# A change to a kernel

A Trainium2 kernel in Tile for eight cores. Each change is traced through the code before it is run; then its result is given, and at the end why.

## The inputs

From the reference program:

~~~python
D_MODEL = 2048
BATCH = 1
SEQ = 256
DEPTH = 1
HEAD_DIM = 128
MOBA_HEADS = D_MODEL // (2 * HEAD_DIM)
MOBA_BLOCK = 256
MOBA_TOPK = 3
MOBA_Q_CHUNK = 64
DIFF_HEADS = D_MODEL // (4 * HEAD_DIM)
DIFF_V_DIM = 2 * HEAD_DIM
DIFF_Q_BLOCK = 128
ROT_DIM = HEAD_DIM // 4
ROPE_THETA = 500000.0
D_FF = 4 * D_MODEL
PLE_DIM = 256
NORM_EPS = 1e-6
MOBA_WIDTH = MOBA_HEADS * HEAD_DIM
DIFF_QK_WIDTH = DIFF_HEADS * 2 * HEAD_DIM
DIFF_V_WIDTH = DIFF_HEADS * DIFF_V_DIM
IN_WIDTH = 3 * MOBA_WIDTH + 2 * DIFF_QK_WIDTH + DIFF_V_WIDTH + 2 * D_MODEL
kernel_name = "hybrid_moba_diffattn_gated_block"
F32 = jnp.float32
_drawn_inputs = setup_float32
def setup_float32(seed: int = 0) -> dict:
    key = jax.random.key(0)
    ks = jax.random.split(key, 24)
    n = lambda k_, shape, s: jax.random.normal(k_, shape, F32) * s
    gain = lambda k_, dim: 1.0 + 0.02 * jax.random.normal(k_, (DEPTH, dim), F32)
    return {
        "x": n(ks[0], (BATCH, SEQ, D_MODEL), 1.0),
        "p": n(ks[1], (DEPTH, BATCH, SEQ, PLE_DIM), 1.0),
        "w_in": n(ks[2], (DEPTH, D_MODEL, IN_WIDTH), D_MODEL ** -0.5),
        "w_br_moba": n(ks[3], (DEPTH, MOBA_WIDTH, D_MODEL), MOBA_WIDTH ** -0.5),
        "w_br_diff": n(ks[4], (DEPTH, DIFF_V_WIDTH, D_MODEL), DIFF_V_WIDTH ** -0.5),
        "w_out": n(ks[5], (DEPTH, D_MODEL, D_MODEL), D_MODEL ** -0.5),
        "lambda_q1": n(ks[6], (DEPTH, HEAD_DIM), 0.1),
        "lambda_k1": n(ks[7], (DEPTH, HEAD_DIM), 0.1),
        "lambda_q2": n(ks[8], (DEPTH, HEAD_DIM), 0.1),
        "lambda_k2": n(ks[9], (DEPTH, HEAD_DIM), 0.1),
        "diff_subln_g": gain(ks[10], DIFF_V_DIM),
        "g_mix_pre": gain(ks[11], D_MODEL),
        "g_mix_post": gain(ks[12], D_MODEL),
        "w_up": n(ks[13], (DEPTH, D_MODEL, D_FF), D_MODEL ** -0.5),
        "w_down": n(ks[14], (DEPTH, D_FF, D_MODEL), D_FF ** -0.5),
        "g_mlp_pre": gain(ks[15], D_MODEL),
        "g_mlp_post": gain(ks[16], D_MODEL),
        "w_ple_proj": n(ks[17], (DEPTH, PLE_DIM, D_MODEL), PLE_DIM ** -0.5),
        "w_ple_gate": n(ks[18], (DEPTH, D_MODEL, D_MODEL), D_MODEL ** -0.5),
        "g_ple_pre": gain(ks[19], D_MODEL),
        "g_ple_post": gain(ks[20], D_MODEL),
    }
def setup_float32(seed=0):
    import zlib
    import numpy as np
    out = dict(_drawn_inputs(seed))
    spreads = {}
    factors = {'diff_subln_g': 4.232,
     'g_mix_post': 4.345,
     'g_mlp_pre': 13.602,
     'g_mlp_post': 19.779,
     'g_ple_pre': 34.001,
     'g_ple_post': 26.587}
    for name, (base, spread) in spreads.items():
        noise = np.random.default_rng([zlib.crc32(name.encode()), seed]).standard_normal(out[name].shape)
        drawn = base * np.exp(spread * noise) if base else spread * noise
        out[name] = __import__('jax').numpy.asarray(drawn.astype(out[name].dtype))
    for name, factor in factors.items():
        out[name] = (out[name] * factor).astype(out[name].dtype)
    return out
def setup_inputs():
    return {k: jnp.asarray(v).astype(jnp.bfloat16) for k, v in setup_float32(0).items()}
~~~

## The kernel

This version passes the check below. Lines that stand in the diff are not repeated here, as marked.

~~~python
import numpy as np
import ml_dtypes
import concourse.bass as bass
from concourse import mybir
F32 = mybir.dt.float32
BF = mybir.dt.bfloat16
ALU = mybir.AluOpType
ACTF = mybir.ActivationFunctionType
AX = mybir.AxisListType
D = 2048
EPS = 1e-6
LAMBDA_INIT = 0.8 - 0.6
SCALE = 128 ** -0.5
CORES = ("core_a", "core_b", "hbm")
def input_shard_spec():
    return {
        "w_br_moba": (None, None, CORES),
        "w_br_diff": (None, None, CORES),
        "w_out": (None, None, CORES),
        "w_up": (None, None, CORES),
        "w_down": (None, CORES, None),
        "w_ple_proj": (None, None, CORES),
        "w_ple_gate": (None, None, CORES),
    }
def _consts():
    half = 16
# ... lines 27 to 36 stand in the diff
    m = np.zeros((8, 128, 4), np.float32)
    for r in range(8):
        d = 1.0 if r >= 4 else 0.0
        m[r, :] = [d, 1 - d, d * EPS + (1 - d), d / 256.0]
    return f, b.astype(ml_dtypes.bfloat16), m
def kernel(tc, ins, outs):
    nc = tc.nc
    cf, cb, cm = _consts()
    cf_d = nc.inline_tensor(cf, name="cst_f")
    cb_d = nc.inline_tensor(cb, name="cst_b")
    cm_d = nc.inline_tensor(cm, name="cst_m")
    x, out = ins["x"][0], outs[0][0]
    groups = [list(range(8))]
    with (
        tc.sbuf_pool(name="w", bufs=1) as wp,
        tc.sbuf_pool(name="s", bufs=1) as sp,
        tc.psum_pool(name="ps", bufs=5) as pmm,
        tc.psum_pool(name="pt", bufs=3) as ptp,
    ):
        def mm_tile(shape, dt=F32):
            return pmm.tile(shape, dt, tag="mm", name="mm")
        def tp_tile(shape, dt=F32):
            return ptp.tile(shape, dt, tag="tp", name="tp")
        def st(name, shape, dt=F32):
            return sp.tile(shape, dt, name=name)
        recv = {}
# ... lines 63 to 92 stand in the diff
        for b in range(2):
            for h in range(2):
# ... lines 95 to 121 stand in the diff
                load(wg[:, kc * 8:kc * 8 + 8, s * 256:(s + 1) * 256],
# ... lines 123 to 151 stand in the diff
                nc.scalar.activation(ex[:, 0:n], ex[:, 0:n], ACTF.Exp)
                nc.scalar.activation(ex[:, 0:n], ex[:, 0:n], ACTF.Ln, bias=1.0)
                nc.scalar.activation(dst, ex[:, 0:n], ACTF.Exp, scale=-1.0)
            xT = [wp.tile([128, 16, 128], BF, name=f"xT{h}") for h in range(2)]
            rstd0, rq, rh = [], [], []
            for b in range(2):
                for h in range(2):
                    tp = tp_tile([128, 8, 128], BF)
                    for k in range(8):
                        kk = b * 8 + k
                        nc.tensor.transpose(tp[:, k], xa[h][:, kk * 128:(kk + 1) * 128], ident)
                    nc.vector.tensor_tensor(
                        out=xT[h][:, b * 8:b * 8 + 8], in0=tp[:],
                        in1=glT[:, b * 8:b * 8 + 8].unsqueeze(2).broadcast_to([128, 8, 128]), op=ALU.mult)
            for h in range(2):
                sq = wp.tile([128, D], BF, name="sqx", tag="wo")
                ss = st(f"ss0{h}", [128, 1])
                nc.scalar.activation(sq[:], xa[h][:], ACTF.Square, accum_out=ss[:])
                r = st(f"r0{h}", [128, 3])
                rsqrt(r[:, 0:1], ss[:], eps_t[:], 1.0 / D)
# ... lines 172 to 184 stand in the diff
            nc.vector.tensor_copy(out=glT2[:], in_=glp2[:])
            pr = st("pr", [128, 2])
# ... lines 187 to 242 stand in the diff
                        last = kt == h
# ... lines 244 to 275 stand in the diff
                rb = st(f"rb{h}", [128, 128])
# ... lines 277 to 299 stand in the diff
                pT = st(f"pT{h}", [128, 2, 128], BF)
                nc.vector.tensor_copy(out=pT[:], in_=tp[:])
                pp = tp_tile([128, 256])
                for k in range(2):
                    nc.tensor.matmul(pp[:], pT[:, k], wpp[:, k], start=k == 0, stop=k == 1)
# ... lines 305 to 375 stand in the diff
                for b in range(2):
                    pz = mm_tile([128, 4, 128])
                    for f in range(4):
                        ff = b * 4 + f
                        for k in range(16):
                            nc.tensor.matmul(pz[:, f].rearrange("p (r t) -> p r t", r=8), wup[ff // 2][:, k, (ff % 2) * 128:(ff % 2) * 128 + 128], u2[:, :, k % 2, k // 2], start=k == 0, stop=k == 15)
# ... lines 382 to 425 stand in the diff
                    in_=recv["f", h][:],
                )
~~~

## The check

Each version is built for the chip and then run in the instruction-level simulator with its race detector on. The run must end, and the outputs must be finite and agree with the reference within bounds. A version can fail by a data race, a semaphore race, a deadlock, NaN or inf, wrong values, a read of memory that it has not written, or a refusal by the build. The simulator fills memory that was never written with NaN and refuses most reads of bytes that still belong to an earlier tile. Tile gives a tile its slot at its first write; tiles of one tag take their slots in the order in which the code first writes them, while other ready work may be reordered; a deadlock over slots is found when the kernel is built.

## Change 1, to the kernel above

~~~diff
--- before.py
+++ after.py
@@ -27,10 +27,11 @@
     inv = 1.0 / (500000.0 ** (np.arange(half, dtype=np.float32) * 2.0 / 32))
     ang = np.arange(256, dtype=np.float32)[:, None] * inv[None, :]
     cs = np.stack([np.cos(ang), np.sin(ang)], axis=1).reshape(2, 128, 2, half)
-    f = np.zeros((128, 64 + 128), np.float32)
+    f = np.zeros((128, 64 + 128 + 16), np.float32)
     f[:, 0:64] = cs.transpose(1, 0, 2, 3).reshape(128, 64)
     p = np.arange(128)
     f[:, 64:192] = (p[:, None] // 8 == p[None, :] // 8).astype(np.float32) / D
+    f[:, 192:208] = (p[:, None] // 8 == np.arange(16)[None, :]).astype(np.float32) / D
     b = np.zeros((128, 256), np.float32)
     b[:, 0:128] = np.eye(128)
     b[:, 128:256] = np.where(p[None, :] <= p[:, None], 0.0, -1e30)
@@ -63,30 +64,36 @@
         for h in range(2):
             recv["o", h] = st(f"ro{h}", [128, 8, 2, 128], BF)
             recv["m", h] = st(f"rm{h}", [128, 8, 2, 128], BF)
-            recv["mo", h] = st(f"rmo{h}", [128, 256], BF)
+            recv["mo", h] = st(f"rmo{h}", [128, 258], BF)
             recv["u2", h] = st(f"ru2{h}", [128, 8, 2, 8, 16], BF)
             recv["ff", h] = st(f"rff{h}", [128, 8, 256], BF)
             recv["u3", h] = st(f"ru3{h}", [128, 8, 16, 16], BF)
+            recv["r", h] = st(f"rr{h}", [1, 8, 16])
             recv["e", h] = st(f"re{h}", [128, 256], BF)
             recv["f", h] = st(f"rf{h}", [128, 8, 256], BF)
         keys = list(recv)
         flow = []
-        def load(out, in_, depth=None):
+        ev = {}
+        def after(i, other):
+            tc.add_manual_dep(
+                i.ins, other.ins.name,
+                mybir.DependencyInfo(mybir.DependencyClass.Sync, mybir.DependencyReason.DATA),
+                reason="keep the DMA queues short for the exchanges")
+        def load(out, in_, depth=None, ev_=None):
             i = nc.sync.dma_start(out=out, in_=in_)
             if depth is not None and len(flow) >= depth:
-                tc.add_manual_dep(
-                    i.ins, flow[-depth].ins.name,
-                    mybir.DependencyInfo(mybir.DependencyClass.Sync, mybir.DependencyReason.DATA),
-                    reason="keep the DMA queues short for the exchanges")
+                after(i, flow[-depth])
+            if ev_ is not None:
+                after(i, ev_)
             flow.append(i)
-        def cload(out, in_):
-            nc.gpsimd.dma_start(out=out, in_=in_)
+        def kview(name):
+            return ins[name][0].rearrange("(k p) f -> p k f", p=128)
         cbt = st("cbt", [128, 256], BF)
         ident, maskb = cbt[:, 0:128], cbt[:, 128:256]
         gl = st("gl", [16, 128], BF)
         gl2 = st("gl2", [6, 128], BF)
-        cft = st("cft", [128, 192])
-        bones = cft[:, 64:192]
+        cft = st("cft", [128, 208])
+        bones, bsel = cft[:, 64:192], cft[:, 192:208]
         nc.scalar.dma_start(out=cbt[:], in_=cb_d[:, :])
         nc.scalar.dma_start(out=gl[:], in_=ins["g_mix_pre"][0].rearrange("(k p) -> k p", p=128))
         xa = [wp.tile([128, D], BF, name=f"x{h}", tag=f"x{h}") for h in range(2)]
@@ -95,27 +102,20 @@
                 load(xa[h][:, b * 1024:(b + 1) * 1024], x[h * 128:(h + 1) * 128, b * 1024:(b + 1) * 1024])
         pid = nc.sync.partition_id()
         base = nc.sync.snap(pid * 256 + (pid // 4) * 2048, min_val=0, max_val=3072 + 768)
-        cload(cft[:], cf_d[:, :])
-        cload(gl2[0:2, :], ins["diff_subln_g"][0].rearrange("(k p) -> k p", p=128))
+        nc.gpsimd.dma_start(out=cft[:], in_=cf_d[:, :])
+        nc.gpsimd.dma_start(out=gl2[0:2, :], in_=ins["diff_subln_g"][0].rearrange("(k p) -> k p", p=128))
         for i, n in enumerate(["lambda_q1", "lambda_k1", "lambda_q2", "lambda_k2"]):
-            cload(gl2[2 + i:3 + i, :], ins[n][0:1, :])
-        gt = {}
-        for n in ["g_mix_post", "g_mlp_pre", "g_mlp_post", "g_ple_pre", "g_ple_post"]:
-            gt[n] = st(n, [128, 256], BF)
-            cload(gt[n][:], ins[n][0].rearrange("(c f) -> c f", c=8).partition_broadcast(16))
-        pt = st("pt", [128, 2, 256], BF)
-        cload(pt[:], ins["p"][0, 0].rearrange("(h t) f -> t h f", h=2))
-        wpp = wp.tile([128, 2, 256], BF, name="wpp")
-        cload(wpp[:], ins["w_ple_proj"][0].rearrange("(k p) f -> p k f", p=128))
-        win = ins["w_in"][0].rearrange("(k p) f -> p k f", p=128)
+            nc.gpsimd.dma_start(out=gl2[2 + i:3 + i, :], in_=ins[n][0:1, :])
+        win = kview("w_in")
         wqkv = wp.tile([128, 16, 768], BF, name="wqkv", tag="wqkv")
-        for kc in range(4):
-            for s in range(3):
-                load(wqkv[:, kc * 4:kc * 4 + 4, s * 256:(s + 1) * 256],
-                     win[:, kc * 4:kc * 4 + 4, bass.ds(base + s * 1024, 256)])
+        for k0, k1 in ((0, 4), (4, 8), (8, 12), (12, 14), (14, 16)):
+            for s in range(2):
+                load(wqkv[:, k0:k1, s * 256:(s + 1) * 256], win[:, k0:k1, bass.ds(base + s * 1024, 256)])
         cmt = st("cmt", [128, 4])
         load(cmt[:], cm_d[bass.ds(pid, 1), :, :].rearrange("a p f -> (a p) f"))
         m_, m1_, mb_, ms_ = (cmt[:, i:i + 1] for i in range(4))
+        for k0, k1 in ((0, 8), (8, 16)):
+            load(wqkv[:, k0:k1, 512:768], win[:, k0:k1, bass.ds(base + 2048, 256)])
         wg = wp.tile([128, 16, 512], BF, name="wg", tag="wg")
         for kc in range(2):
             for s in range(2):
@@ -123,29 +123,43 @@
                      win[:, kc * 8:kc * 8 + 8, bass.ds(pid * 256 + (6144 + s * 2048), 256)])
         wbr = wp.tile([128, 2, 8, 256], BF, name="wbr", tag="wbr")
         for i, n in enumerate(["w_br_moba", "w_br_diff"]):
-            load(wbr[:, i], ins[n][0].rearrange("(k p) f -> p k f", p=128), 3)
+            load(wbr[:, i], kview(n))
         xs = []
         for h in range(2):
             t = st(f"xs{h}", [128, 256], BF)
-            load(t[:], x[bass.ds(pid * 16 + h * 128, 16), :].rearrange("t (c f) -> (t c) f", c=8), 3)
+            load(t[:], x[bass.ds(pid * 16 + h * 128, 16), :].rearrange("t (c f) -> (t c) f", c=8))
             xs.append(t)
-        with tc.collective(replica_groups=groups, shared_outs=[recv[k][:] for k in keys], sems=len(keys)) as cc:
+        gt = {}
+        for n in ["g_mix_post", "g_mlp_pre", "g_mlp_post", "g_ple_pre", "g_ple_post"]:
+            gt[n] = st(n, [128, 256], BF)
+            load(gt[n][:], ins[n][0].rearrange("(c f) -> c f", c=8).partition_broadcast(16))
+        pt = st("pt", [128, 2, 256], BF)
+        load(pt[:], ins["p"][0, 0].rearrange("(h t) f -> t h f", h=2))
+        wpp = wp.tile([128, 2, 256], BF, name="wpp")
+        load(wpp[:], kview("w_ple_proj"))
+        ET = mybir.EngineType
+        with (
+            tc.collective(replica_groups=groups, shared_outs=[recv[k][:] for k in keys], sems=len(keys)) as cc,
+            tc.manual_schedule(engines={ET.PE, ET.Activation, ET.DVE}),
+        ):
             sem = dict(zip(keys, cc.sems))
             def send(key, src, **pattern):
                 inc = cc.remote_dma_broadcast_einops(recv[key][:], src, remote_sem=sem[key], **pattern)
                 cc.wait_inc(sem[key], inc, acquire=[recv[key][:]])
+            nc.scalar.preload_act_table_set("natural_log_exp_and_others")
+            ones = st("ones", [128, 128])
+            nc.vector.memset(ones[:], 1.0)
+            eps_t = st("eps_t", [128, 1])
+            nc.vector.memset(eps_t[:], EPS)
+            coef = st("coef", [128, 2, 2])
+            nc.vector.memset(coef[:, 0, 0:1], 1.0)
             glp = tp_tile([128, 16], BF)
             nc.tensor.transpose(glp[:], gl[:], ident[0:16, 0:16])
             glT = st("glT", [128, 16])
             nc.vector.tensor_copy(out=glT[:], in_=glp[:])
-            ones = st("ones", [128, 128])
-            nc.vector.memset(ones[:], 1.0)
-            eps_t = st("eps_t", [128, 1])
-            nc.vector.memset(eps_t[:], EPS)
-            nc.scalar.preload_act_table_set("natural_log_exp_and_others")
-            def rsqrt(dst, src, bias, scale):
+            def rsqrt(dst, src, bias, scale, power=-0.5):
                 nc.scalar.activation(dst, src, ACTF.Ln, bias=bias, scale=scale)
-                nc.scalar.activation(dst, dst, ACTF.Exp, scale=-0.5)
+                return nc.scalar.activation(dst, dst, ACTF.Exp, scale=power)
             def sigmoid(dst, src, neg_scale, n):
                 ex = wp.tile([128, 512], F32, name="ex", tag="x1")
                 nc.vector.tensor_scalar(ex[:, 0:n], src, neg_scale, 43.0, ALU.mult, ALU.min)
@@ -172,13 +186,18 @@
                 nc.vector.tensor_scalar(r[:, 1:2], r[:, 0:1], SCALE, None, ALU.mult)
                 nc.vector.tensor_scalar(r[:, 2:3], r[:, 0:1], -1.0, None, ALU.mult)
                 rstd0.append(r[:, 0:1]); rq.append(r[:, 1:2]); rh.append(r[:, 2:3])
-            wo = wp.tile([128, 16, 256], BF, name="wo", tag="wo")
-            for kc in range(2):
-                load(wo[:, kc * 8:kc * 8 + 8], ins["w_out"][0].rearrange("(k p) f -> p k f", p=128)[:, kc * 8:kc * 8 + 8], 2)
-            wup = [wp.tile([128, 16, 256], BF, name=f"wup{q}") for q in range(4)]
-            for q in range(4):
-                for kc in range(2):
-                    load(wup[q][:, kc * 8:kc * 8 + 8], ins["w_up"][0].rearrange("(k p) f -> p k f", p=128)[:, kc * 8:kc * 8 + 8, q * 256:(q + 1) * 256], 2)
+            tab = []
+            for h in range(2):
+                cs = cft[:, h * 32:h * 32 + 32].rearrange("p (s f) -> p s f", s=2)
+                t = st(f"tab{h}", [128, 2, 4, 16])
+                for s in range(2):
+                    nc.vector.tensor_scalar(t[:, s, 0:2], cs[:, s:s + 1].broadcast_to([128, 2, 16]), rq[h], None, ALU.mult)
+                    nc.vector.tensor_scalar(t[:, s, 2:4], cs[:, s:s + 1].broadcast_to([128, 2, 16]), rstd0[h], None, ALU.mult)
+                tab.append(t)
+            pq = [mm_tile([128, 512]) for h in range(2)]
+            for k in range(16):
+                for h in range(2):
+                    nc.tensor.matmul(pq[h][:], xT[h][:, k], wqkv[:, k, 0:512], start=k == 0, stop=k == 15)
             glp2 = tp_tile([128, 6], BF)
             nc.tensor.transpose(glp2[:], gl2[:], ident[0:6, 0:6])
             glT2 = st("glT2", [128, 6])
@@ -187,56 +206,43 @@
             nc.vector.tensor_tensor(out=pr[:], in0=glT2[:, 2:6:2], in1=glT2[:, 3:6:2], op=ALU.mult)
             lp = tp_tile([128, 2])
             nc.tensor.matmul(lp[:], ones[:], pr[:], start=True, stop=True)
-            le = st("le", [128, 2])
-            nc.scalar.activation(le[:], lp[:], ACTF.Exp)
-            lam = st("lam", [128, 1])
-            nc.vector.scalar_tensor_tensor(lam[:], le[:, 0:1], LAMBDA_INIT, le[:, 1:2], ALU.add, ALU.subtract)
-            mlam = st("mlam", [128, 1])
-            nc.vector.tensor_tensor(out=mlam[:], in0=lam[:], in1=m_, op=ALU.mult)
-            coef = st("coef", [128, 2, 2])
-            nc.vector.memset(coef[:, 0, 0:1], 1.0)
-            nc.vector.tensor_copy(out=coef[:, 0, 1:2], in_=m_)
-            nc.vector.tensor_scalar(coef[:, 1, 0:1], mlam[:], -1.0, None, ALU.mult)
-            nc.vector.tensor_tensor(out=coef[:, 1, 1:2], in0=m1_, in1=mlam[:], op=ALU.subtract)
-            geff = st("geff", [128, 2])
-            nc.vector.tensor_scalar(geff[:], glT2[:, 0:2], 1.0 - LAMBDA_INIT, -1.0, ALU.mult, ALU.add)
-            nc.vector.tensor_scalar(geff[:], geff[:], m_, 1.0, ALU.mult, ALU.add)
-            onesm = st("onesm", [128, 128], BF)
-            nc.vector.tensor_scalar(onesm[:], ones[:], ms_, None, ALU.mult)
-            pq = [mm_tile([128, 512]) for h in range(2)]
-            pv = [mm_tile([128, 256]) for h in range(2)]
-            for k in range(16):
-                for h in range(2):
-                    nc.tensor.matmul(pq[h][:], xT[h][:, k], wqkv[:, k, 0:512], start=k == 0, stop=k == 15)
-                    nc.tensor.matmul(pv[h][:], xT[h][:, k], wqkv[:, k, 512:768], start=k == 0, stop=k == 15)
-            qkT, v = [], []
-            for h in range(2):
-                cs = cft[:, h * 32:h * 32 + 32].rearrange("p (s f) -> p s f", s=2)
-                tab = st(f"tab{h}", [128, 2, 4, 16])
-                for s in range(2):
-                    nc.vector.tensor_scalar(tab[:, s, 0:2], cs[:, s:s + 1].broadcast_to([128, 2, 16]), rq[h], None, ALU.mult)
-                    nc.vector.tensor_scalar(tab[:, s, 2:4], cs[:, s:s + 1].broadcast_to([128, 2, 16]), rstd0[h], None, ALU.mult)
-                qk = sp.tile([128, 4, 128], BF, name="qk", tag="qk")
-                nc.scalar.activation(qk[:, 0:2], pq[h][:, 0:256].rearrange("p (j d) -> p j d", j=2), ACTF.Copy, scale=rq[h])
-                nc.scalar.activation(qk[:, 2:4], pq[h][:, 256:512].rearrange("p (j d) -> p j d", j=2), ACTF.Copy, scale=rstd0[h])
+            qkT = []
+            for h in range(2):
+                qk = sp.tile([128, 4, 128], BF, name="qk", tag="qk", bufs=2)
                 x12 = pq[h][:].rearrange("p (j d) -> p j d", j=4)[:, :, 0:32].rearrange("p j (a f) -> p j a f", a=2)
                 tc_ = st(f"tc{h}", [128, 4, 2, 16])
                 ts_ = st(f"ts{h}", [128, 4, 2, 16])
-                nc.vector.tensor_tensor(out=tc_[:], in0=x12, in1=tab[:, 0].unsqueeze(2).broadcast_to([128, 4, 2, 16]), op=ALU.mult)
-                nc.vector.tensor_tensor(out=ts_[:], in0=x12, in1=tab[:, 1].unsqueeze(2).broadcast_to([128, 4, 2, 16]), op=ALU.mult)
+                nc.vector.tensor_tensor(out=tc_[:], in0=x12, in1=tab[h][:, 0].unsqueeze(2).broadcast_to([128, 4, 2, 16]), op=ALU.mult)
+                nc.vector.tensor_tensor(out=ts_[:], in0=x12, in1=tab[h][:, 1].unsqueeze(2).broadcast_to([128, 4, 2, 16]), op=ALU.mult)
+                pqv = pq[h][:].rearrange("p (j d) -> p j d", j=4)[:, :, 32:128]
+                nc.scalar.activation(qk[:, 0:2, 32:128], pqv[:, 0:2], ACTF.Copy, scale=rq[h])
+                nc.scalar.activation(qk[:, 2:4, 32:128], pqv[:, 2:4], ACTF.Copy, scale=rstd0[h])
                 nc.vector.tensor_tensor(out=qk[:, :, 0:16], in0=tc_[:, :, 0], in1=ts_[:, :, 1], op=ALU.subtract)
                 nc.vector.tensor_tensor(out=qk[:, :, 16:32], in0=tc_[:, :, 1], in1=ts_[:, :, 0], op=ALU.add)
-                vt = st(f"v{h}", [128, 256], BF)
-                nc.scalar.activation(vt[:], pv[h][:], ACTF.Copy, scale=rstd0[h])
-                v.append(vt)
                 tp = tp_tile([128, 4, 128], BF)
                 for j in range(4):
                     nc.tensor.transpose(tp[:, j], qk[:, j], ident)
                 qT = st(f"qkT{h}", [128, 4, 128], BF)
                 nc.vector.tensor_copy(out=qT[:], in_=tp[:])
                 qkT.append(qT)
-            for h in range(2):
-                nk = (h + 1) * 128
+            le = st("le", [128, 2])
+            nc.scalar.activation(le[:], lp[:], ACTF.Exp)
+            def branch_coefficients():
+                lam = st("lam", [128, 1])
+                nc.vector.scalar_tensor_tensor(lam[:], le[:, 0:1], LAMBDA_INIT, le[:, 1:2], ALU.add, ALU.subtract)
+                mlam = st("mlam", [128, 1])
+                nc.vector.tensor_tensor(out=mlam[:], in0=lam[:], in1=m_, op=ALU.mult)
+                nc.vector.tensor_copy(out=coef[:, 0, 1:2], in_=m_)
+                nc.vector.tensor_scalar(coef[:, 1, 0:1], mlam[:], -1.0, None, ALU.mult)
+                nc.vector.tensor_tensor(out=coef[:, 1, 1:2], in0=m1_, in1=mlam[:], op=ALU.subtract)
+                geff = st("geff", [128, 2])
+                nc.vector.tensor_scalar(geff[:], glT2[:, 0:2], 1.0 - LAMBDA_INIT, -1.0, ALU.mult, ALU.add)
+                nc.vector.tensor_scalar(geff[:], geff[:], m_, 1.0, ALU.mult, ALU.add)
+                onesm = st("onesm", [128, 128], BF)
+                nc.vector.tensor_scalar(onesm[:], ones[:], ms_, None, ALU.mult)
+                return geff, onesm
+            pr_, l, at, v, pos = [], [], [], [None, None], []
+            def scores(h):
                 sc = tp_tile([128, 2, 256])
                 for j in range(2):
                     for kt in range(h + 1):
@@ -244,32 +250,53 @@
                         nc.tensor.matmul(sc[:, j, kt * 128:(kt + 1) * 128], qkT[h][:, j], qkT[kt][:, 2 + j], start=True, stop=not last)
                         if last:
                             nc.tensor.matmul(sc[:, j, kt * 128:(kt + 1) * 128], ident, maskb, start=False, stop=True)
+                return sc
+            def softmax(h, sc):
+                nk = (h + 1) * 128
                 nm = st(f"nm{h}", [128, 2])
                 nc.vector.tensor_reduce(nm[:], sc[:, :, 0:nk], AX.X, ALU.max, negate=True)
-                pr_ = st(f"pr{h}", [128, 2, 256], BF)
-                l = st(f"l{h}", [128, 2])
-                for j in range(2):
-                    nc.scalar.activation(pr_[:, j, 0:nk], sc[:, j, 0:nk], ACTF.Exp, bias=nm[:, j:j + 1], accum_out=l[:, j:j + 1])
+                p_ = st(f"pr{h}", [128, 2, 256], BF)
+                l_ = st(f"l{h}", [128, 2])
+                for j in range(2):
+                    nc.scalar.activation(p_[:, j, 0:nk], sc[:, j, 0:nk], ACTF.Exp, bias=nm[:, j:j + 1], accum_out=l_[:, j:j + 1])
+                pr_.append(p_); l.append(l_)
+            def diag(h):
                 rl = st(f"rl{h}", [128, 2])
-                nc.vector.reciprocal(rl[:], l[:])
+                nc.vector.reciprocal(rl[:], l[h][:])
                 wc = st(f"wc{h}", [128, 2, 2])
                 nc.vector.tensor_tensor(out=wc[:], in0=coef[:], in1=rl[:].unsqueeze(2).broadcast_to([128, 2, 2]), op=ALU.mult)
                 dg = sp.tile([128, 2, 2, 128], BF, name="dg", tag="dg")
                 for i in range(2):
-                    for j in range(2):
-                        nc.vector.tensor_scalar(dg[:, i, j], ident, wc[:, i, j:j + 1], None, ALU.mult)
-                at = st(f"at{h}", [128, 2, 2, 128], BF)
+                    nc.vector.tensor_scalar(dg[:, i, 0], ident, wc[:, i, 0:1], None, ALU.mult)
+                    nc.scalar.activation(dg[:, i, 1], ident, ACTF.Copy, scale=wc[:, i, 1:2])
+                return dg
+            def weights_T(h, dg):
+                a = st(f"at{h}", [128, 2, 2, 128], BF)
                 for kt in range(h + 1):
                     ap_ = tp_tile([128, 2, 128])
                     for i in range(2):
-                        nc.tensor.matmul(ap_[:].rearrange("p a b -> p (a b)"), pr_[:, i, kt * 128:(kt + 1) * 128], dg[:, i].rearrange("p a b -> p (a b)"), start=i == 0, stop=i == 1)
-                    nc.vector.tensor_copy(out=at[:, kt], in_=ap_[:])
+                        nc.tensor.matmul(ap_[:].rearrange("p a b -> p (a b)"), pr_[h][:, i, kt * 128:(kt + 1) * 128], dg[:, i].rearrange("p a b -> p (a b)"), start=i == 0, stop=i == 1)
+                    if kt == 0:
+                        nc.vector.tensor_copy(out=a[:, kt], in_=ap_[:])
+                    else:
+                        nc.scalar.copy(a[:, kt], ap_[:])
+                at.append(a)
+            pv = [mm_tile([128, 256]) for h in range(2)]
+            def v_proj(h, k0, k1):
+                for k in range(k0, k1):
+                    nc.tensor.matmul(pv[h][:], xT[h][:, k], wqkv[:, k, 512:768], start=k == 0, stop=k == 15)
+            def v_evac(h):
+                v[h] = st(f"v{h}", [128, 256], BF)
+                nc.vector.tensor_scalar(v[h][:], pv[h][:], rstd0[h], None, ALU.mult)
+            def head_out(h):
                 po = tp_tile([128, 2, 128])
                 for j in range(2):
                     for kt in range(h + 1):
-                        nc.tensor.matmul(po[:, j], v[kt][:, j * 128:(j + 1) * 128], at[:, kt, j], start=kt == 0, stop=kt == h)
+                        nc.tensor.matmul(po[:, j], v[kt][:, j * 128:(j + 1) * 128], at[h][:, kt, j], start=kt == 0, stop=kt == h)
                 so = st(f"so{h}", [128, 2, 128], BF)
                 nc.scalar.activation(so[:], po[:], ACTF.Square)
+                return po, so
+            def head_norm(h, po, so):
                 pss = tp_tile([128, 128])
                 for j in range(2):
                     nc.tensor.matmul(pss[:], onesm[:], so[:, j], start=j == 0, stop=j == 1)
@@ -277,23 +304,72 @@
                 rsqrt(rb[:], pss[:], mb_, 1.0)
                 ot = st(f"ot{h}", [128, 2, 128], BF)
                 for j in range(2):
-                    nc.vector.scalar_tensor_tensor(ot[:, j], po[:, j], geff[:, j:j + 1], rb[:], ALU.mult, ALU.mult)
+                    ev["o", h] = nc.vector.scalar_tensor_tensor(ot[:, j], po[:, j], geff[:, j:j + 1], rb[:], ALU.mult, ALU.mult)
                 send(("o", h), ot[:], repeat="R p j t -> S p R j t")
+            pgs = [mm_tile([128, 512]) for h in range(2)]
+            def gate_proj(h, k0, k1):
+                for k in range(k0, k1):
+                    nc.tensor.matmul(pgs[h][:], xT[h][:, k], wg[:, k], start=k == 0, stop=k == 15)
             gT = []
-            for h in range(2):
-                pg = mm_tile([128, 512])
-                for k in range(16):
-                    nc.tensor.matmul(pg[:], xT[h][:, k], wg[:, k], start=k == 0, stop=k == 15)
+            def gate_T(h):
                 th = sp.tile([128, 4, 128], BF, name="th", tag="th")
-                sigmoid(th[:].rearrange("p a b -> p (a b)"), pg[:], rh[h], 512)
+                sigmoid(th[:].rearrange("p a b -> p (a b)"), pgs[h][:], rh[h], 512)
                 tp = tp_tile([128, 4, 128], BF)
                 for j in range(4):
                     nc.tensor.transpose(tp[:, j], th[:, j], ident)
                 g_ = st(f"gT{h}", [128, 4, 128], BF)
                 nc.vector.tensor_copy(out=g_[:], in_=tp[:])
                 gT.append(g_)
+            def branches(h):
+                py = mm_tile([128, 2, 2, 128])
+                o = recv["o", h]
+                mx = st(f"mx{h}", [128, 2, 128], BF)
+                for j in range(2):
+                    for i in range(2):
+                        for k in range(8):
+                            nc.tensor.matmul(py[:, j, i], wbr[:, i, k, j * 128:(j + 1) * 128], o[:, i * 4 + k // 2, k % 2], start=k == 0, stop=k == 7)
+                for j in range(2):
+                    ta = sp.tile([128, 2, 128], F32, name="ta", tag="ta", bufs=2)
+                    nc.vector.tensor_tensor(out=ta[:], in0=py[:, j], in1=gT[h][:, j:4:2], op=ALU.mult)
+                    ev["m", h] = nc.vector.tensor_tensor(out=mx[:, j], in0=ta[:, 0], in1=ta[:, 1], op=ALU.add)
+                send(("m", h), mx[:], repeat="R p j t -> S p R j t")
+            sc0 = scores(0)
+            softmax(0, sc0)
+            sc1 = scores(1)
+            v_proj(0, 0, 16)
+            geff, onesm = branch_coefficients()
+            softmax(1, sc1)
+            dg = diag(0)
+            v_evac(0)
+            weights_T(0, dg)
+            v_proj(1, 0, 8)
+            po0, so0 = head_out(0)
+            v_proj(1, 8, 16)
+            dg = diag(1)
+            v_evac(1)
+            weights_T(1, dg)
+            head_norm(0, po0, so0)
+            gate_proj(0, 0, 4)
+            po1, so1 = head_out(1)
+            gate_proj(0, 4, 8)
+            head_norm(1, po1, so1)
+            gate_proj(0, 8, 16)
+            gate_proj(1, 0, 8)
+            gate_T(0)
+            branches(0)
+            gate_proj(1, 8, 16)
+            gate_T(1)
+            branches(1)
+            wo = wp.tile([128, 16, 256], BF, name="wo", tag="wo")
+            for kc in range(2):
+                load(wo[:, kc * 8:kc * 8 + 8], kview("w_out")[:, kc * 8:kc * 8 + 8], ev_=ev["o", 1])
+            wup = [wp.tile([128, 16, 256], BF, name=f"wup{q}") for q in range(4)]
+            def load_up(q, ev_):
+                for kc in range(2):
+                    load(wup[q][:, kc * 8:kc * 8 + 8], kview("w_up")[:, kc * 8:kc * 8 + 8, q * 256:(q + 1) * 256], 2, ev_)
+            load_up(0, ev["m", 1])
             ph = []
-            for h in range(2):
+            def ple_proj(h):
                 tp = tp_tile([128, 2, 128], BF)
                 for k in range(2):
                     nc.tensor.transpose(tp[:, k], pt[:, h, k * 128:(k + 1) * 128], ident)
@@ -305,71 +381,84 @@
                 t = st(f"ph{h}", [128, 256])
                 nc.scalar.activation(t[:], pp[:], ACTF.Copy)
                 ph.append(t)
-            for h in range(2):
-                py = [mm_tile([128, 2, 128]) for i in range(2)]
-                o = recv["o", h]
-                for i in range(2):
-                    for j in range(2):
-                        for k in range(8):
-                            nc.tensor.matmul(py[i][:, j], wbr[:, i, k, j * 128:(j + 1) * 128], o[:, i * 4 + k // 2, k % 2], start=k == 0, stop=k == 7)
-                ta = sp.tile([128, 2, 128], F32, name="ta", tag="ta")
-                tb = sp.tile([128, 2, 128], F32, name="tb", tag="tb")
-                mx = st(f"mx{h}", [128, 2, 128], BF)
-                nc.vector.tensor_tensor(out=ta[:], in0=py[0][:], in1=gT[h][:, 0:2], op=ALU.mult)
-                nc.vector.tensor_tensor(out=tb[:], in0=py[1][:], in1=gT[h][:, 2:4], op=ALU.mult)
-                nc.vector.tensor_tensor(out=mx[:], in0=ta[:], in1=tb[:], op=ALU.add)
-                send(("m", h), mx[:], repeat="R p j t -> S p R j t")
-            for h in range(2):
+            xg2 = []
+            for h in range(2):
+                t = sp.tile([128, 256], F32, name=f"xg{h}", tag=f"at{h}")
+                nc.gpsimd.tensor_tensor(out=t[:], in0=xs[h][:], in1=gt["g_mlp_pre"][:], op=ALU.mult)
+                xg2.append(t)
+            def sumsq(name, src, scale=1.0):
+                sq = sp.tile([128, 256], BF, name="sqj", tag="sqj", bufs=2)
+                ss = st(name, [128, 1])
+                nc.scalar.activation(sq[:], src, ACTF.Square, scale=scale, accum_out=ss[:])
+                return ss
+            def rnorm(name, ss, power=-0.5):
+                pb = tp_tile([128, 1])
+                nc.tensor.matmul(pb[:], bones, ss, start=True, stop=True)
+                r = st(name, [128, 1])
+                rsqrt(r[:], pb[:], eps_t[:], 1.0, power)
+                return r
+            def send_T(key, u, jct):
+                tp = tp_tile([128, 2, 128], BF)
+                for j in range(2):
+                    nc.tensor.transpose(tp[:, j], u[:, j], ident)
+                uT = st(f"{key[0]}T{key[1]}", [128, 256], BF)
+                if jct:
+                    o_ = uT[:].rearrange("p (j c t) -> p j c t", j=2, c=8)
+                else:
+                    o_ = uT[:].rearrange("p (t c j) -> p j c t", j=2, c=8)
+                ev[key] = nc.vector.tensor_copy(out=o_, in_=tp[:].rearrange("p j (t c) -> p j c t", c=8))
+                if jct:
+                    send(key, uT[:].rearrange("p (j c t) -> p j c t", j=2, c=8), repeat="R p j c t -> S p R j c t")
+                else:
+                    send(key, uT[:].rearrange("p (t k) -> p t k", t=16), repeat="R p t k -> S p R t k")
+            h1, hg4, r2sq, h2 = [], [], [], []
+            def out_proj(h):
                 po = mm_tile([128, 256])
                 for k in range(16):
                     nc.tensor.matmul(po[:], recv["m", h][:, k // 2, k % 2], wo[:, k], start=k == 0, stop=k == 15)
-                mo = st(f"mo{h}", [128, 256], BF)
-                nc.vector.tensor_copy(out=mo[:], in_=po[:])
+                mo = st(f"mo{h}", [128, 258], BF)
+                nc.vector.tensor_copy(out=mo[:, 0:256], in_=po[:])
+                sq = sp.tile([128, 256], BF, name="sqj", tag="sqj", bufs=2)
+                ev["mo", h] = nc.scalar.activation(sq[:], po[:], ACTF.Square, accum_out=mo[:, 256:258].bitcast(F32))
                 send(("mo", h), mo[:], rearrange="R (S t) f -> S (t R) f")
-            def rstd_of(name, src):
-                sq = sp.tile([128, 256], BF, name="sqj", tag="sqj", bufs=2)
-                ss = st(name + "s", [128, 1])
-                nc.scalar.activation(sq[:], src, ACTF.Square, accum_out=ss[:])
-                pb = tp_tile([128, 1])
-                nc.tensor.matmul(pb[:], bones, ss[:], start=True, stop=True)
-                r = st(name + "r", [128, 1])
-                rsqrt(r[:], pb[:], eps_t[:], 1.0)
-                return r
-            def add_norm(name, src, g, res):
-                r = rstd_of(name, src)
-                t = sp.tile([128, 256], F32, name="nt", tag="nt", bufs=2)
-                nc.vector.scalar_tensor_tensor(t[:], src, r[:], gt[g][:], ALU.mult, ALU.mult)
-                hh = st(name + "h", [128, 256])
-                nc.vector.tensor_tensor(out=hh[:], in0=t[:], in1=res, op=ALU.add)
-                return hh
-            def norm_T(name, hh, g, order):
-                r = rstd_of(name, hh[:])
+            def mix_norm(h):
+                mo = recv["mo", h]
+                r1 = rnorm(f"r1{h}", mo[:, 256:258].bitcast(F32))
+                a = sp.tile([128, 256], F32, name=f"na{h}", tag="ta", bufs=2)
+                b = sp.tile([128, 256], F32, name=f"nb{h}", tag="nb", bufs=2)
+                nc.vector.tensor_tensor(out=a[:], in0=mo[:, 0:256], in1=gt["g_mix_post"][:], op=ALU.mult)
+                nc.vector.tensor_tensor(out=b[:], in0=a[:], in1=gt["g_mlp_pre"][:], op=ALU.mult)
                 u = sp.tile([128, 2, 128], BF, name="nu", tag="nu", bufs=2)
-                nc.vector.scalar_tensor_tensor(u[:].rearrange("p a b -> p (a b)"), hh[:], r[:], gt[g][:], ALU.mult, ALU.mult)
-                tp = tp_tile([128, 2, 128], BF)
-                for j in range(2):
-                    nc.tensor.transpose(tp[:, j], u[:, j], ident)
-                uT = st(name + "T", [128, 256], BF)
-                if order == "jct":
-                    o_ = uT[:].rearrange("p (j c t) -> p j c t", j=2, c=8)
-                else:
-                    o_ = uT[:].rearrange("p (t c j) -> p j c t", j=2, c=8)
-                nc.vector.tensor_copy(out=o_, in_=tp[:].rearrange("p j (t c) -> p j c t", c=8))
-                return uT
-            h1 = []
-            for h in range(2):
-                hh = add_norm(f"n1{h}", recv["mo", h][:], "g_mix_post", xs[h][:])
+                nc.vector.scalar_tensor_tensor(u[:].rearrange("p a b -> p (a b)"), b[:], r1[:], xg2[h][:], ALU.mult, ALU.add)
+                send_T(("u2", h), u, True)
+                hh = sp.tile([128, 256], F32, name=f"h1{h}", tag=f"gT{h}")
+                nc.vector.scalar_tensor_tensor(hh[:], a[:], r1[:], xs[h][:], ALU.mult, ALU.add)
                 h1.append(hh)
-                uT = norm_T(f"n2{h}", hh, "g_mlp_pre", "jct")
-                send(("u2", h), uT[:].rearrange("p (j c t) -> p j c t", j=2, c=8), repeat="R p j c t -> S p R j c t")
+            def mix_norm_rest(h):
+                ss = sumsq(f"s2{h}", h1[h][:])
+                r2sq.append(rnorm(f"r2{h}", ss[:], -1.0))
+                t = sp.tile([128, 256], F32, name=f"hg{h}", tag=f"pr{h}")
+                nc.gpsimd.tensor_tensor(out=t[:], in0=h1[h][:], in1=gt["g_ple_pre"][:], op=ALU.mult)
+                hg4.append(t)
+            out_proj(0)
+            ple_proj(0)
+            out_proj(1)
+            load_up(1, ev["mo", 1])
+            ple_proj(1)
+            mix_norm(0)
+            mix_norm(1)
+            mix_norm_rest(0)
+            mix_norm_rest(1)
+            load_up(2, ev["u2", 0])
+            load_up(3, ev["u2", 1])
             wdnA = wp.tile([128, 6, D], BF, name="wdnA", tag="wqkv")
             wdnB = wp.tile([128, 2, D], BF, name="wdnB", tag="wbr")
             wdn = [wdnA[:, f] if f < 6 else wdnB[:, f - 6] for f in range(8)]
             for kc in range(8):
-                load(wdn[kc], ins["w_down"][0].rearrange("(k p) f -> p k f", p=128)[:, kc], 2)
+                load(wdn[kc], kview("w_down")[:, kc], 4)
             wpg = wp.tile([128, 16, 256], BF, name="wpg", tag="wg")
             for kc in range(2):
-                load(wpg[:, kc * 8:kc * 8 + 8], ins["w_ple_gate"][0].rearrange("(k p) f -> p k f", p=128)[:, kc * 8:kc * 8 + 8], 2)
+                load(wpg[:, kc * 8:kc * 8 + 8], kview("w_ple_gate")[:, kc * 8:kc * 8 + 8], 4)
             aT = [st(f"aT{h}", [128, 8, 128], BF) for h in range(2)]
             for h in range(2):
                 u2 = recv["u2", h]
@@ -382,44 +471,85 @@
                     rz = sp.tile([128, 4, 128], BF, name="rz", tag="rz", bufs=2)
                     nc.scalar.activation(rz[:], pz[:], ACTF.Relu)
                     nc.vector.tensor_tensor(out=aT[h][:, b * 4:b * 4 + 4], in0=pz[:], in1=rz[:], op=ALU.mult)
-            for h in range(2):
-                fo = wp.tile([128, 4, 512], BF, name=f"fo{h}", tag=f"x{h}")
-                for n in range(4):
-                    pd = mm_tile([128, 512])
-                    for f in range(8):
-                        nc.tensor.matmul(pd[:], aT[h][:, f], wdn[f][:, n * 512:(n + 1) * 512], start=f == 0, stop=f == 7)
-                    if n % 2:
-                        nc.vector.tensor_copy(out=fo[:, n], in_=pd[:])
-                    else:
-                        nc.scalar.copy(fo[:, n], pd[:])
-                send(("ff", h), fo[:].rearrange("p n f -> p (n f)"), rearrange="R (S t) (c f) -> S (t c) R f", sizes={"c": 8})
-            h2 = []
-            for h in range(2):
+            fo = [wp.tile([128, 4, 512], BF, name=f"fo{h}", tag=f"x{h}") for h in range(2)]
+            def down(h, n):
+                pd = mm_tile([128, 512])
+                for f in range(8):
+                    nc.tensor.matmul(pd[:], aT[h][:, f], wdn[f][:, n * 512:(n + 1) * 512], start=f == 0, stop=f == 7)
+                if n % 2:
+                    nc.vector.tensor_copy(out=fo[h][:, n], in_=pd[:])
+                else:
+                    nc.scalar.copy(fo[h][:, n], pd[:])
+                if n == 3:
+                    send(("ff", h), fo[h][:].rearrange("p n f -> p (n f)"), rearrange="R (S t) (c f) -> S (t c) R f", sizes={"c": 8})
+            mid = {}
+            def mlp_norm_a(h):
                 pf = mm_tile([128, 256])
                 for r in range(8):
                     nc.tensor.matmul(pf[:], ident, recv["ff", h][:, r], start=r == 0, stop=r == 7)
-                hh = add_norm(f"n3{h}", pf[:], "g_mlp_post", h1[h][:])
+                ss = sumsq(f"s3{h}", pf[:], r2sq[h][:])
+                a = sp.tile([128, 256], F32, name=f"na{h}", tag="ta", bufs=2)
+                b = sp.tile([128, 256], F32, name=f"nb{h}", tag="nb", bufs=2)
+                nc.vector.scalar_tensor_tensor(a[:], pf[:], r2sq[h][:], gt["g_mlp_post"][:], ALU.mult, ALU.mult)
+                nc.vector.tensor_tensor(out=b[:], in0=a[:], in1=gt["g_ple_pre"][:], op=ALU.mult)
+                mid[h] = (ss, a, b)
+            def mlp_norm_b(h):
+                ss, a, b = mid[h]
+                r3 = rnorm(f"r3{h}", ss[:])
+                u = sp.tile([128, 2, 128], BF, name="nu", tag="nu", bufs=2)
+                nc.vector.scalar_tensor_tensor(u[:].rearrange("p a b -> p (a b)"), b[:], r3[:], hg4[h][:], ALU.mult, ALU.add)
+                hh = sp.tile([128, 256], F32, name=f"h2{h}", tag=f"qkT{h}")
+                nc.vector.scalar_tensor_tensor(hh[:], a[:], r3[:], h1[h][:], ALU.mult, ALU.add)
+                send_T(("u3", h), u, False)
                 h2.append(hh)
-                uT = norm_T(f"n4{h}", hh, "g_ple_pre", "tcj")
-                send(("u3", h), uT[:].rearrange("p (t k) -> p t k", t=16), repeat="R p t k -> S p R t k")
-            for h in range(2):
+                mid[h] = sumsq(f"s4{h}", hh[:])
+            def mlp_norm_c(h):
+                pb = tp_tile([1, 16])
+                nc.tensor.matmul(pb[:], mid[h][:], bsel, start=True, stop=True)
+                r = st(f"r4{h}", [1, 16])
+                rsqrt(r[:], pb[:], eps_t[0:1, :], 1.0)
+                send(("r", h), r[:], repeat="R p t -> S p R t")
+            mones = st("mones", [1, 1])
+            nc.gpsimd.memset(mones[:], -1.0)
+            def ple_gate(h):
                 u3 = recv["u3", h]
                 pg = mm_tile([128, 256])
                 for k in range(16):
                     nc.tensor.matmul(pg[:], u3[:, :, :, k].rearrange("p r t -> p (r t)"), wpg[:, k], start=k == 0, stop=k == 15)
+                pr4 = tp_tile([128, 1])
+                nc.tensor.matmul(pr4[:], recv["r", h][:].rearrange("p r t -> p (r t)"), mones[:], start=True, stop=True)
+                r4 = st(f"r4n{h}", [128, 1])
+                nc.vector.tensor_copy(out=r4[:], in_=pr4[:])
                 th = sp.tile([128, 256], F32, name="pth", tag="nt", bufs=2)
-                sigmoid(th[:], pg[:], -1.0, 256)
+                sigmoid(th[:], pg[:], r4[:], 256)
                 e = st(f"e{h}", [128, 256], BF)
                 nc.vector.tensor_tensor(out=e[:], in0=th[:], in1=ph[h][:], op=ALU.mult)
                 send(("e", h), e[:], rearrange="R (S t) f -> S (t R) f")
-            for h in range(2):
+            def final(h):
                 re = recv["e", h]
-                r = rstd_of(f"n5{h}", re[:])
+                ss = sumsq(f"s5{h}", re[:])
                 t = sp.tile([128, 256], F32, name="nt", tag="nt", bufs=2)
-                nc.vector.scalar_tensor_tensor(t[:], re[:], r[:], gt["g_ple_post"][:], ALU.mult, ALU.mult)
+                nc.vector.tensor_tensor(out=t[:], in0=re[:], in1=gt["g_ple_post"][:], op=ALU.mult)
+                r5 = rnorm(f"r5{h}", ss[:])
                 fin = st(f"fin{h}", [128, 256], BF)
-                nc.vector.tensor_tensor(out=fin[:], in0=t[:], in1=h2[h][:], op=ALU.add)
+                nc.vector.scalar_tensor_tensor(fin[:], t[:], r5[:], h2[h][:], ALU.mult, ALU.add)
                 send(("f", h), fin[:], repeat="R p f -> S p R f")
+            for n in range(4):
+                down(0, n)
+            down(1, 0)
+            down(1, 1)
+            mlp_norm_a(0)
+            down(1, 2)
+            mlp_norm_b(0)
+            down(1, 3)
+            mlp_norm_c(0)
+            ple_gate(0)
+            mlp_norm_a(1)
+            mlp_norm_b(1)
+            mlp_norm_c(1)
+            final(0)
+            ple_gate(1)
+            final(1)
             for h in range(2):
                 nc.sync.dma_start(
                     out=out[h * 128:(h + 1) * 128, :].rearrange("(r t) (c f) -> (t c) r f", r=8, c=8),
~~~

### Trace

1. Hunks in diff order.
   - `_consts`: `f` grows to 208 columns; `bsel` sits in 192:208.
   - recv: `mo` becomes 258 columns, and a new `r` of [1,8,16] F32 takes the keys from 16 to 18, with as many semaphores.
   - Loads: `load` gains `ev_`, `after` is split out, and several Pool loads move to `nc.sync`. `wqkv` is cut differently, with V columns last.
   - A manual schedule on PE, Activation and DVE is opened. The attention phase becomes functions that interleave `pv`, `pgs` and head work on tags `mm` and `tp`.
   - SBUF tags `at`, `gT`, `pr`, `qkT` are reused for `xg`, `h1`, `hg`, `h2`. `ta` and `qk` get bufs=2, and `nb` is new.
   - Norms: r1 comes from sent sums, r2 moves behind the MLP as `r2sq`, and r4 is sent through `r`.
   - The tail interleaves `down`, the norms and the gates.

2. Loads. The `wqkv` cuts (0,4),(4,8),(8,12),(12,14),(14,16) cover k 0..15 for columns 0:512, and (0,8),(8,16) cover 512:768. For pid 7, base is 1792+2048=3840, inside `max_val`; base+2048+256 is 6144, where the gate columns begin. The broadcast loads of `gt` keep their patterns on another queue with no cast. Nothing is left unwritten.

3. Manual dependencies: can a load wait on something that needs that load? `wo` waits on `ev["o", 1]`, which precedes any use of `wo`. `load_up(0)` waits on `ev["m", 1]`, needing `wbr` and `wg`, which carry no event. `load_up(1)` waits on `ev["mo", 1]`, which needs `wo`. `load_up(2)` and `load_up(3)` wait on `u2`, before any `wup` read. Every edge points backward in the code, and each `ev` key is set before it is read.

4. PSUM tag `mm`, 5 slots. First writes run pq0, pq1, pv0, pv1, pgs0, pgs1, py0, py1. The sixth, pgs1, needs pq0, whose readers in the qk loop stand earlier. py0 needs pq1, or pv0 after `v_evac(0)`, all earlier. Later `po`, `pz`, `pd`, `pf`, `pg` are each drained in the function that fills them. No release stands after the write that needs it.

5. PSUM tag `tp`, 3 slots. `lp` is read only by `le` after the qk loop, so lp, tp(h0), tp(h1) fill three slots at most; `le` precedes sc0. Then come sc0, sc1, ap(0) and po0: sc0 ends in `softmax(0)` and sc1 in `softmax(1)`, both before `weights_T(0)`. po0 stays while the two `ap_` of h=1 take the other slots; pss0 takes one drained by its copy. `head_norm(0)` frees po0. po1 and pss1 repeat this. No cycle appears.

6. Are accumulation groups broken by interleaving? `v_proj(1, 0, 8)`, `head_out(0)`, `v_proj(1, 8, 16)` write different tiles, and a tile has its own bank, so a start clears no other group's bits. The Trainium skill's PSUM page confines that clearing to one bank and the written quadrants. `py` is [128,2,2,128] F32 = 2048 bytes, one bank, with four groups run one after another, so finished data stays. DVE reads only after all 32 matmuls in code order.

7. `branches`: `py[:, j]` holds i=0,1. `gT[h][:, j:4:2]` yields indices j and j+2; the gate layout is s*2+j, so these are s=0,1. The sum of `ta[:, 0]` and `ta[:, 1]` is right.

8. The qk tile: ACT writes 32:128 of all four heads, DVE writes 0:16 and 16:32. All 128 columns are written before the transposes.

9. `mo`: columns 256:258 start at byte 512, 4-byte aligned, and are filled through `accum_out=mo[:, 256:258].bitcast(F32)`; the accumulator is fp32. The send puts token t of sender R at row t*8+R, and `bones` sums the eight rows over D. This gives the mean square over 2048 columns.

10. Algebra. `u` = (a·r1+xs)·g_mlp_pre, without r2. The activation pz·relu(pz) is quadratic and positively homogeneous, so r2² remains; `power=-1.0` gives 1/(mean+eps), which is r2². `mlp_norm_a` applies it both in the Square scale and in `a`. Rows of `ff` are (t c), the order of `r2sq`. Then h2 = a·r3+h1, and u3 carries h2·g_ple_pre.

11. r4: `pb[1,16]` has lhsT [128,1] and rhs `bsel` [128,16], so entry t is the mean for token t. Each core receives [1,8,16]; r·16+t matches `u3` rows "r t". The K=1 matmul with `mones` gives −r4 in [128,1], used as `neg_scale`. The pattern has the same form as "R p f -> S p R f". Values stay finite: the clamp at 43 remains.

12. Tag `x1`: order is xa[1], ex, ex, fo1, ex, ex. fo1 is first written in `down(1, 0)` and its send follows `down(1, 3)`; the next `ex` is in `ple_gate(0)`, after that. Does the send of ff1 need anything later? Its data come from `aT` and `wdn`. PE waiting for ff0 in `mlp_norm_a(0)` is met by sends placed after `down(0, 3)` on every core, so no cross-core cycle forms.

13. Other shared tags: xg after `at` (read by `head_out`), h1 after `gT` (read by `branches`), hg after `pr` (read by `weights_T`), h2 after `qkT` (read by `scores`). All are 1024 bytes per partition, with last readers earlier in code. `ta`, `nb`, `nt` and `nu` never need more than two live tiles. `wdnA`, `wdnB`, `wpg` follow the last uses of `wqkv`, `wbr`, `wg`.

14. Space, padded to 32 bytes. `w` pool: 8192+24576+16384+8192+8192+8192+32768+1024=107520. recv: 2×26144=52288. Constants, loads and coefficients 8736; qk, tc, ts, qkT 6144; attention, gates and `ta` 15616; the rest 21280. The sum is 211584 against about 212992 (the Trainium skill's SBUF page: about 208 KiB usable). Against the earlier version: +2048 nb, +1024 qk, +1024 `r`, +288 small, −4096 for four `hh`, so +288. It fits by about 1,200.

15. Operand legality: Pool touches only SBUF (`xg`, `hg`, `mones`). Each VectorE instruction has one PSUM tensor input at most. ACT takes [128,1] scales in SBUF. How the one-partition remote send is encoded stays open, as the helper is not printed.

16. Weighing: no certain fault was found. The riskiest new access is the `r` exchange read by `pr4`, closed by `cc.wait_inc(sem[key], inc, acquire=[recv[key][:]])` inside `send`. Remaining doubt lies in the tight space and the manual schedule's slots. The forecast is a pass.

Verdict before the run: it passes the check (chance of passing: 77 in 100).

### Result

The version produced NaN or inf.

~~~text
concourse.bass_interp.WorkerFailure: Worker process crashed during simulation: 6 (exit code 1), 7 (exit code 1), 8 (exit code 1)
Worker 6 raised bass_rust.NonfiniteError: mo0_659 has 1 nan elements, 0.02422480620155039%
(The other workers' errors are in this exception's `raised`, and on stderr.)
~~~

## Trying a fix

Worker 6 reports one nan in `mo0_659`, 0.0242248 % of what was read: 1 in 4128, which is 16 rows of 258, one receiver's slice in `send(("mo", h), mo[:], ...)`. The change appended the fp32 sum of squares through `accum_out=mo[:, 256:258].bitcast(F32)`, but sends the row as BF. The sum's low 16 mantissa bits are then a bf16 element of their own; about one row in 256 has all eight exponent bits set there. With 1024 rows per `h`, about four such elements are expected, though every sum is finite. The repair can give the exchange a dtype in which every element is finite. Typing `mo` and `recv["mo", h]` as F32 [128, 129] does: a finite bf16 pair is a finite fp32, and the sum stays whole. Splitting the sum would cost precision or instructions. No other printed send carries bitcast data.

~~~diff
--- before.py
+++ after.py
@@ -65,5 +65,5 @@
             recv["o", h] = st(f"ro{h}", [128, 8, 2, 128], BF)
             recv["m", h] = st(f"rm{h}", [128, 8, 2, 128], BF)
-            recv["mo", h] = st(f"rmo{h}", [128, 258], BF)
+            recv["mo", h] = st(f"rmo{h}", [128, 129])
             recv["u2", h] = st(f"ru2{h}", [128, 8, 2, 8, 16], BF)
             recv["ff", h] = st(f"rff{h}", [128, 8, 256], BF)
@@ -417,15 +417,15 @@
                 for k in range(16):
                     nc.tensor.matmul(po[:], recv["m", h][:, k // 2, k % 2], wo[:, k], start=k == 0, stop=k == 15)
-                mo = st(f"mo{h}", [128, 258], BF)
-                nc.vector.tensor_copy(out=mo[:, 0:256], in_=po[:])
+                mo = st(f"mo{h}", [128, 129])
+                nc.vector.tensor_copy(out=mo[:, 0:128].bitcast(BF), in_=po[:])
                 sq = sp.tile([128, 256], BF, name="sqj", tag="sqj", bufs=2)
-                ev["mo", h] = nc.scalar.activation(sq[:], po[:], ACTF.Square, accum_out=mo[:, 256:258].bitcast(F32))
+                ev["mo", h] = nc.scalar.activation(sq[:], po[:], ACTF.Square, accum_out=mo[:, 128:129])
                 send(("mo", h), mo[:], rearrange="R (S t) f -> S (t R) f")
             def mix_norm(h):
                 mo = recv["mo", h]
-                r1 = rnorm(f"r1{h}", mo[:, 256:258].bitcast(F32))
+                r1 = rnorm(f"r1{h}", mo[:, 128:129])
                 a = sp.tile([128, 256], F32, name=f"na{h}", tag="ta", bufs=2)
                 b = sp.tile([128, 256], F32, name=f"nb{h}", tag="nb", bufs=2)
-                nc.vector.tensor_tensor(out=a[:], in0=mo[:, 0:256], in1=gt["g_mix_post"][:], op=ALU.mult)
+                nc.vector.tensor_tensor(out=a[:], in0=mo[:, 0:128].bitcast(BF), in1=gt["g_mix_post"][:], op=ALU.mult)
                 nc.vector.tensor_tensor(out=b[:], in0=a[:], in1=gt["g_mlp_pre"][:], op=ALU.mult)
                 u = sp.tile([128, 2, 128], BF, name="nu", tag="nu", bufs=2)
~~~

The upper half of each packed fp32 is a finite bf16, so no packed element has an all-ones exponent, and column 128 is a finite sum. A row keeps its 516 bytes, so space, semaphores and send pattern stay as they were. The new risk is `bitcast(BF)` from a wider dtype, of which the code prints only the opposite direction. A later fault in the one-partition `r` exchange or the reordered tail may have been hidden. A pass is likely. Chance of passing: 85 in 100.

The patched version passed the check.

The run confirms that typing the exchange as fp32 removes the report, that `bitcast(BF)` from an fp32 tile is accepted, and that the one-partition `r` exchange and the reordered tail pass; no chip ran it. The patch only quiets the check: the same 516 bytes per row travel, and the same values are read back. It adds no order and gives up no part of the change. The printed lines show no other place to mend.

## Why change 1 failed

The rule is the simulator's, and it is read from the message's count of one element in 4128 and from the run of the patch: the source of a send with `rearrange=`, as here, is tested for NaN in the dtype under which the send reads it, whatever the bits mean to their writer. Before the change `mo` held 256 columns of real bf16 values, and the sum of squares was taken after receipt, so no send carried half of an fp32 number.

On a chip the copy moves the bytes unchanged (both sides bf16, no cast) and `mix_norm` bitcasts them back to fp32, so only the checker objects.

The trace in hindsight. Step 9 went wrong. It quoted `accum_out=mo[:, 256:258].bitcast(F32)`, checked the byte offset 512, the 4-byte alignment and the row order, and took the sum to travel as an fp32 number. It did not ask under which dtype the send reads those four bytes; `mo = st(f"mo{h}", [128, 258], BF)` and `send(("mo", h), mo[:], ...)` answer that. Step 11 asked about finiteness only for the sigmoid clamp, and step 16 named the `r` exchange as the riskiest access; `r` is declared F32 at both ends, and the patched version keeps it. The space doubt that step 16 drew from the count of step 14 did not come true: the patched version keeps the size of every tile in bytes, and it builds.

To carry over. When a change packs fp32 bits into a bf16 tile through `bitcast`, check every instruction or exchange that reads the tile as bf16: in this simulator the low half can read as NaN, though a plain copy moves the bytes intact.
